# A change to a kernel

A Trainium2 kernel in Tile. Each change is traced through the code before it is run; then its result is given, and at the end why.

## The reference

~~~python
import jax, jax.numpy as jnp
from jax import lax
import numpy as np
D_MODEL = 1024
BATCH = 1
SEQ = 2048
DEPTH = 1
GRID_W = 64
NA_HEADS = 8
NA_HEAD_DIM = 64
D_ATTN = NA_HEADS * NA_HEAD_DIM
NA_KH = 8
NA_KW = 16
Q_BLOCK_W = 16
K_BLOCK_W = 2 * NA_KW
N_COL_BLOCKS = GRID_W // Q_BLOCK_W
CONV_CH = 512
CONV_K = 31
D_FF = 2816
FFN_CONV_K = 3
D_IN = 3 * D_ATTN + 2 * CONV_CH + 2 * D_MODEL
EPS = 1e-6
NEG = -1e30
kernel_name = "hybrid_natten_conformer_convffn_block"
def _rmsnorm(x, g):
    xf = x.astype(jnp.float32)
    y = xf * lax.rsqrt(jnp.mean(xf * xf, axis=-1, keepdims=True) + EPS)
    return (y * g.astype(jnp.float32)).astype(x.dtype)
def _layernorm(x, g, b):
    xf = x.astype(jnp.float32)
    mu = jnp.mean(xf, axis=-1, keepdims=True)
    var = jnp.mean(jnp.square(xf - mu), axis=-1, keepdims=True)
    y = (xf - mu) * lax.rsqrt(var + EPS)
    return (y * g.astype(jnp.float32) + b.astype(jnp.float32)).astype(x.dtype)
def _dwconv_centred(x, w, b):
    k = w.shape[0]
    pad = k // 2
    y = lax.conv_general_dilated(
        x, w[:, None, :].astype(x.dtype), window_strides=(1,), padding=[(pad, pad)],
        dimension_numbers=("NWC", "WIO", "NWC"), feature_group_count=x.shape[-1])
    return y + b.astype(x.dtype)
def _neighbourhood_attention(q, k, v, rpb):
    bsz, s, h, dh = q.shape
    rows = s // GRID_W
    kh = min(NA_KH, rows)
    scale = NA_HEAD_DIM ** -0.5
    qg = q.reshape(bsz, rows, GRID_W, h, dh)
    kg = k.reshape(bsz, rows, GRID_W, h, dh)
    vg = v.reshape(bsz, rows, GRID_W, h, dh)
    col = jnp.arange(GRID_W)
    col_start = jnp.clip(col - NA_KW // 2, 0, GRID_W - NA_KW)
    blk_start = jnp.minimum(col_start[jnp.arange(N_COL_BLOCKS) * Q_BLOCK_W],
                            GRID_W - K_BLOCK_W)
    key_col = blk_start[:, None] + jnp.arange(K_BLOCK_W)
    q_col = col.reshape(N_COL_BLOCKS, Q_BLOCK_W)
    cs = col_start.reshape(N_COL_BLOCKS, Q_BLOCK_W)
    kc = key_col[:, None, :]
    in_win = (kc >= cs[..., None]) & (kc < cs[..., None] + NA_KW)
    col_off = jnp.clip(kc - q_col[..., None] + NA_KW - 1, 0, 2 * NA_KW - 2)
    rpb_col = rpb.astype(jnp.float32)[:, :, col_off]
    mask = in_win[None, None, :, :, None, :]
    def one_row(r):
        rs = jnp.clip(r - kh // 2, 0, rows - kh)
        q_r = lax.dynamic_index_in_dim(qg, r, axis=1, keepdims=False)
        q_r = q_r.reshape(bsz, N_COL_BLOCKS, Q_BLOCK_W, h, dh)
        k_r = lax.dynamic_slice_in_dim(kg, rs, kh, axis=1)[:, :, key_col]
        v_r = lax.dynamic_slice_in_dim(vg, rs, kh, axis=1)[:, :, key_col]
        row_off = rs + jnp.arange(kh) - r + NA_KH - 1
        bias = jnp.take(rpb_col, row_off, axis=1).transpose(0, 2, 3, 1, 4)
        sc = jnp.einsum("bnqhd,bknjhd->bhnqkj", q_r, k_r).astype(jnp.float32) * scale
        sc = jnp.where(mask, sc + bias[None], NEG)
        p = jax.nn.softmax(sc.reshape(bsz, h, N_COL_BLOCKS, Q_BLOCK_W, kh * K_BLOCK_W), axis=-1)
        p = p.reshape(sc.shape).astype(v.dtype)
        o = jnp.einsum("bhnqkj,bknjhd->bnqhd", p, v_r)
        return o.reshape(bsz, GRID_W, h * dh)
    out = lax.map(one_row, jnp.arange(rows))
    return out.transpose(1, 0, 2, 3).reshape(bsz, s, h * dh)
def setup_inputs(seed: int = 0) -> dict:
    key = jax.random.key(seed)
    ks = jax.random.split(key, 20)
    n = jax.random.normal
    f32 = jnp.float32
    L = DEPTH
    return {
        "x": n(ks[0], (BATCH, SEQ, D_MODEL), f32),
        "norm1_g": 1.0 + 0.05 * n(ks[1], (L, D_MODEL), f32),
        "w_in": n(ks[2], (L, D_MODEL, D_IN), f32) * D_MODEL ** -0.5,
        "b_in": 0.01 * n(ks[3], (L, D_IN), f32),
        "rpb": 0.1 * n(ks[4], (L, NA_HEADS, 2 * NA_KH - 1, 2 * NA_KW - 1), f32),
        "w_na_out": n(ks[5], (L, D_ATTN, D_MODEL), f32) * D_ATTN ** -0.5,
        "conv_dw_w": n(ks[6], (L, CONV_K, CONV_CH), f32) * CONV_K ** -0.5,
        "conv_dw_b": 0.01 * n(ks[7], (L, CONV_CH), f32),
        "conv_ln_g": 1.0 + 0.05 * n(ks[8], (L, CONV_CH), f32),
        "conv_ln_b": 0.01 * n(ks[9], (L, CONV_CH), f32),
        "w_conv_out": n(ks[10], (L, CONV_CH, D_MODEL), f32) * CONV_CH ** -0.5,
        "w_out": n(ks[11], (L, D_MODEL, D_MODEL), f32) * D_MODEL ** -0.5,
        "norm2_g": 1.0 + 0.05 * n(ks[12], (L, D_MODEL), f32),
        "w_up": n(ks[13], (L, D_MODEL, 2 * D_FF), f32) * D_MODEL ** -0.5,
        "ffn_dw_w": n(ks[14], (L, FFN_CONV_K, 2 * D_FF), f32) * FFN_CONV_K ** -0.5,
        "ffn_dw_b": 0.01 * n(ks[15], (L, 2 * D_FF), f32),
        "w_down": n(ks[16], (L, D_FF, D_MODEL), f32) * D_FF ** -0.5,
        "norm_f_g": 1.0 + 0.05 * n(ks[17], (D_MODEL,), f32),
    }
def reference(x, norm1_g, w_in, b_in, rpb, w_na_out, conv_dw_w, conv_dw_b, conv_ln_g,
              conv_ln_b, w_conv_out, w_out, norm2_g, w_up, ffn_dw_w, ffn_dw_b, w_down,
              norm_f_g):
    bsz, s, _ = x.shape
    splits = np.cumsum([D_ATTN, D_ATTN, D_ATTN, CONV_CH, CONV_CH, D_MODEL]).tolist()
    for l in range(DEPTH):
        h = _rmsnorm(x, norm1_g[l])
        z = h @ w_in[l] + b_in[l]
        q, k, v, c_a, c_b, g_a, g_b = jnp.split(z, splits, axis=-1)
        qh = q.reshape(bsz, s, NA_HEADS, NA_HEAD_DIM)
        kh = k.reshape(bsz, s, NA_HEADS, NA_HEAD_DIM)
        vh = v.reshape(bsz, s, NA_HEADS, NA_HEAD_DIM)
        br_a = _neighbourhood_attention(qh, kh, vh, rpb[l]) @ w_na_out[l]
        u = c_a * jax.nn.sigmoid(c_b)
        u = _dwconv_centred(u, conv_dw_w[l], conv_dw_b[l])
        u = jax.nn.silu(_layernorm(u, conv_ln_g[l], conv_ln_b[l]))
        br_b = u @ w_conv_out[l]
        merged = jax.nn.sigmoid(g_a) * br_a + jax.nn.sigmoid(g_b) * br_b
        x = x + merged @ w_out[l]
        h2 = _rmsnorm(x, norm2_g[l])
        up = _dwconv_centred(h2 @ w_up[l], ffn_dw_w[l], ffn_dw_b[l])
        gate, val = jnp.split(up, 2, axis=-1)
        x = x + (jax.nn.gelu(gate, approximate=False) * val) @ w_down[l]
    return _rmsnorm(x, norm_f_g)
_drawn_inputs = setup_inputs
def setup_inputs(seed=0):
    import zlib
    import numpy as np
    out = dict(_drawn_inputs(seed))
    spreads = {}
    factors = {'b_in': 8.0,
     'rpb': 7.15,
     'conv_dw_b': 8.0,
     'conv_ln_g': 2.821,
     'conv_ln_b': 8.0,
     'ffn_dw_b': 7.514}
    for name, (base, spread) in spreads.items():
        noise = np.random.default_rng([zlib.crc32(name.encode()), seed]).standard_normal(out[name].shape)
        drawn = base * np.exp(spread * noise) if base else spread * noise
        out[name] = __import__('jax').numpy.asarray(drawn.astype(out[name].dtype))
    for name, factor in factors.items():
        out[name] = (out[name] * factor).astype(out[name].dtype)
    return out
~~~

## The kernel

This version passes the check below. Parts that the changes do not touch are left out, as marked.

~~~python
import itertools
from contextlib import ExitStack
import numpy as np
import concourse.bacc as _bacc
import concourse.bass as bass
import concourse.tile as tile
from concourse import mybir
from concourse.bass_utils import run_bass_kernel_spmd as _run
from concourse.masks import make_identity
F32 = mybir.dt.float32
F32R = mybir.dt.float32r
BF16 = mybir.dt.bfloat16
# ... lines 13 to 15 left out
PSUM = bass.MemoryType.PSUM
DRAM = bass.MemoryType.DRAM
S = 2048
D = 1024
KC = D // 128
HALF = 1024
# ... lines 22 to 24 left out
FF = 2816
NF = FF // 128
EPS = 1e-6
NEG = -1e30
BIG = 3.0e38
COL_START = (0, 8, 24, 32)
# ... lines 31 to 33 left out
BANKS = (
# ... lines 35 to 37 left out
    ((6, ((2, 3), (3, 1))), (7, ((3, 2),))),
)
C_BIN, C_G1, C_G2, C_DWB, C_LNG, C_LNB, C_FFB = 0, 36, 44, 52, 56, 60, 64
# ... lines 41 to 53 stand in the diff
        for q in range(16):
            cs = min(max(16 * n + q - 8, 0), 48)
# ... lines 56 to 59 left out
class Block:
    def __init__(self, tc, ctx, a):
        self.tc, self.nc, self.ctx, self.a = tc, tc.nc, ctx, a
    def T(self, shape, dtype=F32, name="t"):
        tag = self.tags.get(name, "e")
        return self.tp.tile(shape, dtype, name=name, tag=tag, bufs=self.bufs[tag])
    def split(self, hi, lo, src):
        self.nc.scalar.activation(hi, src, AF.Copy)
        self.nc.vector.tensor_tensor(lo, src, hi.bitcast(F32), op=ALU.subtract)
    def split_weights(self, raw):
        wh = self.wp.tile([128, 8, 128], F32R, name="wh", tag="wh")
        wl = self.wp.tile([128, 8, 128], F32R, name="wl", tag="wl")
        self.split(wh, wl, raw)
        return wh, wl
    def raw(self, *shape):
        return self.wp.tile(list(shape) or [128, 8, 128], F32, name="wraw", tag="wraw", bufs=NRAW)
    def col(self, base, i):
        return self.cols[:, base + i : base + i + 1]
    def rsqrt(self, y, v, t):
        nc = self.nc
        nc.vector.tensor_scalar(y.bitcast(I32), v.bitcast(I32), 1, None, ALU.arith_shift_right)
        nc.vector.tensor_scalar(y.bitcast(I32), y.bitcast(I32), -1.0, float(0x5F3759DF), ALU.mult, ALU.add)
        nc.vector.tensor_scalar(v, v, -0.5, None, ALU.mult)
        for _ in range(3):
            if y.shape[-1] == 1:
                nc.vector.scalar_tensor_tensor(t, y, y, v, ALU.mult, ALU.mult)
            else:
                nc.vector.tensor_tensor(t, y, y, op=ALU.mult)
                nc.vector.tensor_tensor(t, t, v, op=ALU.mult)
            nc.vector.scalar_tensor_tensor(y, t, 1.5, y, ALU.add, ALU.mult)
    def rstd(self, ms, n):
        v, r, t = [self.sp.tile([128, 1], F32, name=x, tag=x) for x in ("v", "r", "rt")]
# ... lines 92 to 99 stand in the diff
    def constants(self):
        nc, a = self.nc, self.a
        cp = self.cp
        self.ident = cp.tile([128, 128], F32, name="ident")
# ... lines 104 to 108 left out
        self.ones = cp.tile([128, 128], F32R, name="ones")
        one = self.T([128, 128], name="one")
# ... lines 111 to 117 left out
            ps = self.pp.tile([128, 512], F32, name="pt", tag="pt")
# ... lines 119 to 138 left out
    def bias_tables(self):
        nc, a = self.nc, self.a
        self.bd = self.dp.tile([HEADS, 3, 128, 1280], F32, name="bd")
        pad = self.dp.tile([8, 15, 64], F32, name="rpad")
# ... lines 143 to 148 stand in the diff
        nc.sync.dma_start(pad.rearrange("h r c -> (h r) c"), z)
        for q in range(16):
# ... lines 151 to 163 stand in the diff
            )
            nc.vector.tensor_copy(e[:, 7:15], f[:, 3:11])
# ... lines 166 to 175 left out
        for n in (2, 1, 0):
            for qr in range(8):
# ... lines 178 to 184 left out
                    put(n, qr, 896, 12, ev, 7 - qr)
                else:
# ... lines 187 to 197 stand in the diff
            g = self.col(gcol, kc)
            nc.scalar.activation(hi, ps[:, :n], AF.Copy, scale=g)
            nc.vector.scalar_tensor_tensor(lo, ps[:, :n], g, hi.bitcast(F32), ALU.mult, ALU.subtract)
            yield
    def x_tiles(self, t0, n, tile):
        xs = [tile() for _ in range(n)]
        for i, x in enumerate(xs):
# ... lines 205 to 211 stand in the diff
        yield from self.transposed(xs, C_G1, lambda kc: [X[kc][:, o + c : o + c + w] for o in (0, 512)])
    def matmuls(self, w, X):
        wh, wl = w
        ps = self.pp.tile([128, 512], F32, name="mm", tag="mm")
        mm = self.nc.tensor.matmul
        for kc in range(KC):
# ... lines 218 to 224 left out
    def w_in(self, chunk):
        raw = self.raw()
        w = self.a["w_in"][0].rearrange("(k p) c -> p k c", p=128)
        self.nc.sync.dma_start(raw, w[:, :, chunk * 128 : chunk * 128 + 128])
        return self.split_weights(raw)
    def piece(self, chunk, w, X, t0):
# ... lines 231 to 237 stand in the diff
            for b in range(2):
                yield from self.piece(i, w, X[b], half * HALF + b * 512)
    def pair(self, i, j, X, half):
# ... lines 241 to 260 left out
        hi = self.T([128, 4, 128], F32R, name="qh")
        lo = self.T([128, 4, 128], F32R, name="ql")
# ... lines 263 to 270 left out
        hi = self.T([128, 512], F32R, name="kh")
        lo = self.T([128, 512], F32R, name="kl")
        nc.scalar.activation(hi, ps, AF.Identity, bias=b)
# ... lines 274 to 277 left out
    def end_v(self, chunk, ps, t0):
        nc = self.nc
        v = self.T([128, 512], name="vT")
        nc.scalar.activation(v, ps, AF.Identity, bias=self.col(C_BIN, chunk))
        def rest():
            pt = self.pp.tile([128, 512], F32, name="pt", tag="s")
# ... lines 284 to 286 left out
            for j in range(2):
# ... lines 288 to 291 left out
                t = t0 + j * 256
                c = (chunk - 8) * 256
                nc.sync.dma_start(
# ... lines 295 to 300 stand in the diff
        t = self.T([128, 512], name="sig")
        nc.scalar.activation(t, ps, AF.Tanh, scale=0.5, bias=self.bhalf[:, chunk : chunk + 1])
        nc.vector.tensor_scalar(t, t, 0.5, 0.5, ALU.mult, ALU.add)
# ... lines 304 to 313 left out
        nc.scalar.activation(t, ps, AF.Tanh, scale=0.5, bias=self.bhalf[:, chunk : chunk + 1])
        i = chunk - 20
        nc.sync.dma_start(self.gs[i // 8, (i % 8) * 128 : (i % 8) * 128 + 128, t0 : t0 + 512], t)
    def conv(self, t0, n):
        nc = self.nc
        lo, hi = max(t0 - 15, 0), min(t0 + n + 15, S)
        off = lo - (t0 - 15)
        for i in range(4):
# ... lines 322 to 328 left out
            acc = self.cvp.tile([128, n], F32, name="acc", tag="acc")
# ... lines 330 to 336 left out
            yield
    def channel_mean(self, hi, lo):
        ps = self.pp.tile([128, 512], F32, name="pt", tag="pt")
# ... lines 340 to 414 stand in the diff
        if n == 0:
            if h % 2 == 0:
                state["att"] = P.tile([128, S], F32, name="att", tag="att", bufs=1)
# ... lines 418 to 430 left out
        return dict(state, h=h, n=n, probs=[])
    def att_scores(self, u):
        nc, P = self.nc, self.atp
        kv = u["ks"].rearrange("p (r c) -> p r c", c=64)
        q, bias, st = u["q"], u["bias"], COL_START[u["n"]]
        for rt in range(4):
# ... lines 437 to 446 left out
                )
            b0, bw = BIAS_COLS[rt]
# ... lines 449 to 499 stand in the diff
        nc.vector.tensor_tensor(
            att[mine].rearrange("p (r c) -> p r c", c=64)[:, :, n * 16 : n * 16 + 16],
            ot[mine].rearrange("p (r c) -> p r c", c=16),
# ... lines 503 to 509 stand in the diff
                hi = self.T([128, 512], F32R, name="ah")
                lo = self.T([128, 512], F32R, name="al")
                self.split(hi, lo, att[:, qd * 512 : qd * 512 + 512])
                for s, x in ((0, hi), (1, lo)):
                    nc.sync.dma_start(self.at[ch, qd, s, :], x.bitcast(F32))
    def flush(self):
# ... lines 516 to 534 stand in the diff
            return [[pool.tile([128, w], F32R, name="act", tag="act") for _ in range(KC)] for _ in range(2)]
        def drain(*gens):
            for g in gens:
                for _ in g:
# ... lines 539 to 545 stand in the diff
                X0 = acts(xp, 1024)
                first = self.pair(16, 12, X0, 0)
                h0 = self.hT(X0[0], 0, xs[0])
# ... lines 549 to 552 left out
                self.mix(itertools.islice(first, 95), (chain(h0, self.hT(X0[1], 0, xs[1])), 6 * MM_US))
                for _ in first:
                    pass
# ... lines 556 to 597 stand in the diff
                    t = self.ap.tile([128, 1028], F32R, name="act", tag="act")
                    nc.sync.dma_start(
# ... lines 600 to 622 stand in the diff
                nc.scalar.activation(m[:, 0:512], t[:, 0], AF.Copy, scale=0.5)
                nc.vector.scalar_tensor_tensor(
# ... lines 625 to 694 stand in the diff
            for kc in kcs:
                for x, y in ((0, 0), (0, 1), (1, 0)):
                    for b in range(3):
                        mm(
                            ps[:, b, 0:344],
                            w[x][:, kc],
                            H[kc][y][:, 342 * b : 342 * b + 344],
# ... lines 702 to 724 stand in the diff
                    c = self.fp.tile([128, 3, 342], F32, name=f"c{e}", tag=f"c{e}", bufs=2 - e)
                    tap = lambda k: self.fw[:, k * 2 * NF + ch : k * 2 * NF + ch + 1]
                    nc.scalar.activation(c, ps[:, :, 1:343], AF.Identity, scale=tap(1), bias=self.col(C_FFB, ch))
# ... lines 728 to 738 left out
        def down_group(j, G):
# ... lines 740 to 747 left out
            for tt in range(8):
                tok = slice(tt * 128, tt * 128 + 128)
                for nh in range(2):
                    c = slice(nh * 512, nh * 512 + 512)
                    ps = self.fps.tile([128, 512], F32, name="dn", tag="dn")
                    for e in range(2):
# ... lines 754 to 756 left out
                        mm(ps, gl[:, tok], wh[:, c], start=False, stop=e == 1)
                    nc.vector.tensor_tensor(acc[tt][:, c], ps, acc[tt][:, c], op=ALU.add)
# ... lines 759 to 771 stand in the diff
            k["reuse_waits"] = "tile"
        return self.tc.tile_pool(name=name, bufs=bufs, **k)
    def run(self):
        tc, nc, ctx = self.tc, self.nc, self.ctx
# ... lines 776 to 784 left out
        self.ys = dt("ys", [CC, S])
        self.cs = dt("cs", [CC, 4, 2, 512])
        self.at = dt("at", [512, 4, 2, 512])
# ... lines 788 to 798 stand in the diff
        with ExitStack() as c:
            self.pp = _Psum(pool(c, "psb", 1, space=PSUM), {"mm": 2, "s": 2, "pt": 2})
# ... lines 801 to 803 left out
        with ExitStack() as c:
            self.fp = pool(c, "f", 1)
            self.fps = pool(c, "fps", 2, space=PSUM)
            self.gf = self.fp.tile([128, D], F32, name="gf")
# ... lines 808 to 822 stand in the diff
]
def kernel(**inputs):
# ... lines 825 to 837 left out
~~~

## The check

Each version is built for the chip and then run in the instruction-level simulator with its race detector on. The run must end, and the outputs must be finite and agree with the reference within bounds. A version can fail by a data race, a semaphore race, a deadlock, NaN or inf, wrong values, a read of memory that it has not written, or a refusal by the build. The simulator fills memory that was never written with NaN and refuses most reads of bytes that still belong to an earlier tile. Tile gives a tile its slot at its first write; tiles of one tag take their slots in the order in which the code first writes them, while other ready work may be reordered; a deadlock over slots is found when the kernel is built. The race detector takes semaphore waits and drains, with what follows from them, as order. Queue order serves between TensorE's matmuls and transposes, except in the row-tile case below; on another engine it does not order a compute instruction's write after an earlier compute instruction's read, whatever the distance. It also counts as data races, when nothing orders them, two engines on one PSUM bank and 32-partition quadrant, reads included; two matmuls from different row tiles of one tiling mode into one bank and quadrant; and two Pool instructions in which different Q7 cores both read or both write the same 16 partitions, the cores being counted from each operand's start partition. A wait on an engine's compute instruction covers its earlier compute instructions. Most reads of SBUF or PSUM bytes last written under another tensor's name are refused, padding included.

## Change 1, to the kernel above

~~~diff
--- before.py
+++ after.py
@@ -41,13 +41,14 @@
 NACT = 16
 NRAW = 3
 MM_US = 0.216
-CV_A, ATT_P, LN_A = 3.4, 0.54, 2
+CV_A, CV_T, ATT_P, LN_A, LN_P = 3.4, 8.0, 0.52, 4, 9.0
+POOL_TT = (0, 2, 4, 6)
+E_A, AV_LAG, LN_B = 10, 2, 4.5
 _LN = ("y", "sq", "lt", "ch", "cl", "yh", "yl", "sh", "sl")
-TAGS_A = {n: "x" for n in (*_LN, "x", "re", "rt", "colsrc", "one")}
-BUFS_A = {"x": 5, "e": 6}
-TAGS_B = {"gt": "gt", "x": "x", "y": "y", "sq": "y", "lt": "y", "lv": "lv", "lr": "lr"}
-TAGS_B |= {n: "st" for n in ("h2", "ch", "cl", "yh", "yl", "sh", "sl")}
-BUFS_B = {"gt": 2, "x": 3, "y": 2, "lv": 1, "lr": 1, "st": 3}
+TAGS_A = {}
+BUFS_A = {"e": E_A}
+TAGS_B = {"gt": "gt", "x": "x", "lv": "lv", "lr": "lr", "h2": "h2"} | {n: "l" for n in _LN}
+BUFS_B = {"gt": 2, "x": 4, "l": 7, "lv": 1, "lr": 1, "h2": 4}
 def column_mask():
     m = np.full((HEADS, 16, 3, 32), NEG, np.float32)
     for n in (0, 1, 3):
@@ -92,8 +93,7 @@
         self.nc.vector.tensor_scalar(v, ms, 1.0 / n, EPS, ALU.mult, ALU.add)
         self.rsqrt(r, v, t)
         return r
-    def sumsq(self, x):
-        junk = self.sp.tile([128, D], BF16, name="junk", tag="junk", bufs=1)
+    def sumsq(self, x, junk):
         ms = self.sp.tile([128, 1], F32, name="ms", tag="ms")
         self.nc.scalar.activation(junk, x, AF.Square, accum_out=ms)
         return ms
@@ -143,6 +143,15 @@
         rtd = self.dp.tile([3, 16, 120, 32], F32, name="rtd")
         full = self.dp.tile([128, 3, 15, 32], F32, name="rfull")
         ext = self.dp.tile([128, 3, 23, 32], F32, name="rext")
+        pad3 = self.T([128, 48], name="zero")
+        nc.vector.memset(pad3, 0.0)
+        for c, w in ((0, 1), (S + 1, 3)):
+            for s in range(2):
+                nc.sync.dma_start(
+                    self.h2[s, :, :, c : c + w].rearrange("k p t -> p k t"),
+                    pad3[:, s * 24 : s * 24 + 8 * w].rearrange("p (k t) -> p k t", t=w),
+                )
+        yield
         z = self.T([120, 64], name="rz")
         nc.vector.memset(z, 0.0)
         nc.sync.dma_start(z[:, 16:47], a["rpb"].rearrange("o h r c -> (o h r) c"))
@@ -151,13 +160,17 @@
             nc.sync.dma_start(
                 rtd[:, q], bass.AP(pad.tensor, pad.offset + 15 - q, [[8, 3], [64, 120], [1, 32]])
             )
+            if q % 2:
+                yield
         m = self.T([128, 3, 32], name="rm")
         nc.sync.dma_start(m.rearrange("p n c -> p (n c)"), a["mask"])
         for n in range(3):
             f = self.T([128, 15, 32], name="rt")
             for h in range(HEADS):
                 nc.sync.dma_start(f[h * 16 : h * 16 + 16], rtd[n, :, h * 15 : h * 15 + 15, :])
-            e = self.T([128, 23, 32], name="re")
+                if h % 2:
+                    yield
+            e = self.xt.tile([128, 23, 32], F32, name="re", tag="xt")
             nc.vector.memset(e, NEG)
             nc.vector.scalar_tensor_tensor(
                 f, f, 8.0, m[:, n : n + 1, :].broadcast_to([128, 15, 32]), ALU.mult, ALU.add
@@ -187,11 +200,11 @@
                     put(n, qr, 896, 4, ev, 0)
                     put(n, qr, 1024, 8, fv, 7 - qr)
                 yield
-    def transposed(self, xs, gcol, dst):
+    def transposed(self, xs, gcol, dst, tags=("s", "pt")):
         nc = self.nc
         n = len(xs) * 128
         for kc in range(KC):
-            ps = self.pp.tile([128, 512], F32, name="pt", tag=("s", "pt")[kc % 2])
+            ps = self.pp.tile([128, 512], F32, name="pt", tag=tags[kc % 2])
             for i, x in enumerate(xs):
                 nc.tensor.transpose(ps[:, i * 128 : i * 128 + 128], x[:, kc * 128 : kc * 128 + 128], self.ident)
             hi, lo = dst(kc)
@@ -205,7 +218,8 @@
             self.nc.sync.dma_start(x, self.a["x"][0, t0 + i * 128 : t0 + i * 128 + 128, :])
         return xs
     def hT(self, X, c, xs):
-        rs = [self.rstd(self.sumsq(x), D) for x in xs]
+        junk = lambda: self.xt.tile([128, D], BF16, name="junk", tag="junk", bufs=1)
+        rs = [self.rstd(self.sumsq(x, junk()), D) for x in xs]
         for x, r in zip(xs, rs):
             self.nc.vector.tensor_scalar(x, x, r, None, ALU.mult)
         w = len(xs) * 128
@@ -231,7 +245,8 @@
         ps = yield from self.matmuls(w, X)
         kind = ("q", "k", "v", "a", "b")[chunk // 4] if chunk < 20 else "g"
         getattr(self, "end_" + kind)(chunk, ps, t0)
-        self.done.add((chunk, t0))
+        if kind != "v":
+            self.done.add((chunk, t0))
     def chunks(self, ids, X, half):
         for i in ids:
             w = self.w_in(i)
@@ -295,6 +310,7 @@
                     self.vs[t : t + 256, c : c + 256].rearrange("(t p) c -> p t c", p=128),
                     o.rearrange("p t h s c -> p t (h s c)").bitcast(F32),
                 )
+            self.done.add((chunk, t0))
         self.later.append(rest)
     def end_b(self, chunk, ps, t0):
         nc = self.nc
@@ -340,75 +356,81 @@
         for j, t in enumerate((hi, lo)):
             for c in range(4):
                 self.nc.tensor.matmul(
-                    ps[:, :256], self.ones, t[:, c], start=(j == 0 and c == 0), stop=(j == 1 and c == 3)
+                    ps[:, :128], self.ones, t[:, c], start=(j == 0 and c == 0), stop=(j == 1 and c == 3)
                 )
-        return ps
-    def layernorm(self, p):
+        return ps[:, 0:128]
+    def layernorm(self, p, ahead=False):
         nc = self.nc
-        t0 = p * 256
-        y = self.T([128, 4, 256], name="y")
-        nc.sync.dma_start(y, self.ys[:, t0 : t0 + 256].rearrange("(c p) t -> p c t", p=128))
-        yh = self.T([128, 4, 256], F32R, name="yh")
-        yl = self.T([128, 4, 256], F32R, name="yl")
+        T = lambda name, dt=F32: self.T([128, 4, 128], dt, name=name)
+        all4 = lambda x: x.rearrange("p (o t) -> p o t", o=1).broadcast_to([128, 4, 128])
+        def load(p):
+            y = self.Y[p] = T("y")
+            nc.sync.dma_start(y, self.ys[:, p * 128 : p * 128 + 128].rearrange("(c p) t -> p c t", p=128))
+        if p not in self.Y:
+            load(p)
+            yield
+        y = self.Y.pop(p)
+        yh, yl = T("yh", F32R), T("yl", F32R)
         self.split(yh, yl, y)
         yield
         mu = self.channel_mean(yh, yl)
-        nc.vector.tensor_tensor(
-            y, y, mu[:, 0:256].rearrange("p (o t) -> p o t", o=1).broadcast_to([128, 4, 256]), op=ALU.subtract
-        )
+        nc.vector.tensor_tensor(y, y, all4(mu), op=ALU.subtract)
         yield
-        sq = self.T([128, 4, 256], name="sq")
+        sq, sh, sl = T("sq"), T("sh", F32R), T("sl", F32R)
         nc.scalar.activation(sq, y, AF.Square)
-        sh = self.T([128, 4, 256], F32R, name="sh")
-        sl = self.T([128, 4, 256], F32R, name="sl")
         self.split(sh, sl, sq)
+        if ahead:
+            load(p + 1)
         yield
         var = self.channel_mean(sh, sl)
-        v = self.T([128, 2, 256], name="lv")
-        r = self.T([128, 1, 256], name="lr")
-        nc.vector.tensor_scalar(v[:, 0], var[:, 0:256], EPS, None, ALU.add)
-        self.rsqrt(r[:, 0], v[:, 0], v[:, 1])
-        nc.vector.tensor_tensor(
-            y, y, r.broadcast_to([128, 4, 256]), op=ALU.mult
-        )
+        v = self.T([128, 2, 128], name="lv")
+        r = self.T([128, 128], name="lr")
+        nc.vector.tensor_scalar(v[:, 0], var, EPS, None, ALU.add)
+        self.rsqrt(r, v[:, 0], v[:, 1])
+        nc.vector.tensor_tensor(y, y, all4(r), op=ALU.mult)
         for c in range(4):
             nc.vector.tensor_scalar(y[:, c], y[:, c], self.col(C_LNG, c), self.col(C_LNB, c), ALU.mult, ALU.add)
-        t = self.T([128, 4, 256], name="lt")
+        t = T("lt")
         nc.scalar.activation(t, y, AF.Tanh, scale=0.5)
         yield
         nc.vector.scalar_tensor_tensor(t, t, 1.0, y, ALU.add, ALU.mult)
-        hi = self.T([128, 4, 256], F32R, name="ch")
-        lo = self.T([128, 4, 256], F32R, name="cl")
+        hi, lo = T("ch", F32R), T("cl", F32R)
         nc.scalar.activation(hi, t, AF.Copy, scale=0.5)
         nc.vector.scalar_tensor_tensor(lo, t, 0.5, hi.bitcast(F32), ALU.mult, ALU.subtract)
-        qd, off = p // 2, (p % 2) * 256
+        qd, off = p // 4, p % 4 * 128
         for s, x in ((0, hi), (1, lo)):
             nc.sync.dma_start(
-                self.cs[:, qd, s, off : off + 256].rearrange("(c p) t -> p c t", p=128), x.bitcast(F32)
+                self.cs[:, qd, s, off : off + 128].rearrange("(c p) t -> p c t", p=128), x.bitcast(F32)
             )
         yield
     def attention(self):
         units = [(h, n) for h in range(HEADS) for n in range(4)]
-        state = {}
-        cur, scores = None, iter(())
+        state, todo = {}, []
+        cur = None
         for u in [*units, None]:
-            nxt = None
+            nxt, scores = None, iter(())
             if u:
                 need = {(c + u[0] // 2, t0) for c in (0, 4, 8) for t0 in range(0, S, 512)}
                 while not need <= self.done:
                     yield
-                self.flush()
                 nxt = self.att_loads(*u, state)
                 scores = self.att_scores(nxt)
                 yield
-            for k, _ in enumerate(self.att_values(cur) if cur else ()):
+            for bank in range(4 if cur else 0):
+                todo.append((cur, bank, *self.att_transpose(cur, bank)))
                 yield
-                if k in (1, 3, 5, 6):
-                    next(scores, None)
+                if len(todo) > AV_LAG:
+                    self.att_values(*todo.pop(0))
                     yield
+                for _ in scores:
+                    yield
+                    break
             for _ in scores:
                 yield
             cur = nxt
+        for t in todo:
+            self.att_values(*t)
+            yield
     def att_loads(self, h, n, state):
         nc, P = self.nc, self.atp
         rows = slice(h * 64, h * 64 + 64)
@@ -449,51 +471,48 @@
             t = P.tile([128, 512], F32, name="ts", tag="ts")
             mx = self.sp.tile([128, 1], F32, name="mx", tag="mx")
             nc.vector.tensor_tensor_reduce(t[:, :w], ps[:, :w], bias[:, b0 : b0 + bw], -0.125, BIG, ALU.add, ALU.min, mx)
-            p = P.tile([128, w], F32, name="p", tag=f"p{rt}", bufs=1)
+            p = P.tile([128, w], F32, name="p", tag=f"p{rt}")
             sm = self.sp.tile([128, 1], F32, name="sm", tag="sm")
             nc.scalar.activation(p, t[:, :w], AF.Exp, bias=mx, scale=-1.0, accum_out=sm)
             rc = self.sp.tile([128, 1], F32, name="rc", tag="rc")
             nc.vector.reciprocal(rc, sm)
-            nc.scalar.activation(p, p, AF.Copy, scale=rc)
+            nc.vector.tensor_scalar(p, p, rc, None, ALU.mult)
             u["probs"].append(p)
             yield
-    def att_values(self, u):
+    def att_transpose(self, u, bank):
+        nc, P = self.nc, self.atp
+        pt = self.pp.tile([128, 512], F32, name="pt", tag="pt")
+        parts = [x for _, ps in BANKS[bank] for x in ps]
+        for i, (rt, ch) in enumerate(parts):
+            nc.tensor.transpose(
+                pt[:, i * 128 : i * 128 + 128], u["probs"][rt][:, ch * 128 : ch * 128 + 128], self.ident
+            )
+        c = len(parts) * 128
+        ph = P.tile([128, 512], F32R, name="ph", tag="ph", bufs=AV_LAG + 1)
+        pl = P.tile([128, 512], F32R, name="pl", tag="pl", bufs=AV_LAG + 1)
+        self.split(ph[:, :c], pl[:, :c], pt[:, :c])
+        return ph, pl
+    def att_values(self, u, bank, ph, pl):
         nc, P = self.nc, self.atp
         h, n, v, att = u["h"], u["n"], u["v"], u["att"]
-        ot = self.pp.tile([128, 512], F32, name="ot", tag="ot")
-        def av(bank, ph, pl):
-            c = 0
-            for g, parts in bank:
-                q0, wq = parts[0][0] * 128, len(parts) * 128
-                for s, x in ((0, ph), (1, pl)):
-                    nc.tensor.matmul(
-                        ot[:, q0 : q0 + wq],
-                        v[:, g],
-                        x[:, c : c + wq],
-                        start=(g == 0 and s == 0),
-                        stop=(g == 7 and s == 1),
-                        skip_group_check=True,
-                    )
-                c += wq
-        todo = None
-        for bank in BANKS:
-            pt = self.pp.tile([128, 512], F32, name="pt", tag="pt")
-            c = 0
-            for g, parts in bank:
-                for rt, ch in parts:
-                    nc.tensor.transpose(
-                        pt[:, c : c + 128], u["probs"][rt][:, ch * 128 : ch * 128 + 128], self.ident
-                    )
-                    c += 128
-            ph = P.tile([128, 512], F32R, name="ph", tag="ph")
-            pl = P.tile([128, 512], F32R, name="pl", tag="pl")
-            self.split(ph[:, :c], pl[:, :c], pt[:, :c])
-            yield
-            if todo:
-                av(*todo)
-                yield
-            todo = (bank, ph, pl)
-        av(*todo)
+        if bank == 0:
+            u["ot"] = self.pp.tile([128, 512], F32, name="ot", tag="ot")
+        ot = u["ot"]
+        c = 0
+        for g, parts in BANKS[bank]:
+            q0, wq = parts[0][0] * 128, len(parts) * 128
+            for s, x in ((0, ph), (1, pl)):
+                nc.tensor.matmul(
+                    ot[:, q0 : q0 + wq],
+                    v[:, g],
+                    x[:, c : c + wq],
+                    start=(g == 0 and s == 0),
+                    stop=(g == 7 and s == 1),
+                    skip_group_check=True,
+                )
+            c += wq
+        if bank < 3:
+            return
         mine, other = (slice(0, 64), slice(64, 128)) if h % 2 == 0 else (slice(64, 128), slice(0, 64))
         tmp = P.tile([128, 512], F32, name="tmp", tag="ts")
         nc.scalar.activation(tmp[mine], ot[other], AF.Copy)
@@ -503,7 +522,6 @@
             tmp[mine].rearrange("p (r c) -> p r c", c=16),
             op=ALU.add,
         )
-        yield
         if h % 2 == 1 and n == 3:
             ch = slice((h // 2) * 128, (h // 2) * 128 + 128)
             for qd in range(4):
@@ -516,19 +534,20 @@
         while self.later:
             self.later.pop(0)()
     def mix(self, main, *sides):
-        due = [0.0] * len(sides)
+        self.sides = [[gen, period, 0.0] for gen, period in sides]
         for _ in main:
             if self.later and self.wait > 0:
                 self.wait -= 1
             elif self.later:
                 self.later.pop(0)()
                 self.wait = 12
-            for n, (gen, period) in enumerate(sides):
-                due[n] += MM_US
-                while due[n] >= period:
-                    due[n] -= period
-                    next(gen, None)
+            for side in self.sides:
+                side[2] += MM_US
+                while side[2] >= side[1]:
+                    side[2] -= side[1]
+                    next(side[0], None)
     def phase_a(self):
+        self.Y = {}
         self.later, self.wait, self.sig, self.done = [], 12, {}, set()
         chain = itertools.chain
         def acts(pool, w):
@@ -539,7 +558,7 @@
                     pass
             self.flush()
         with self.tc.manual_schedule(engines={mybir.EngineType.PE}):
-            with self.pool("x0", 16) as xp:
+            with self.pool("x0", 16) as xp, self.pool("xt", 4) as self.xt:
                 tile = lambda: self.ap.tile([128, 1028], F32, name="act", tag="act")[:, :D]
                 xs = [self.x_tiles(0, 4, tile)]
                 self.constants()
@@ -556,42 +575,41 @@
                 X1 = acts(self.ap, 1028)
                 def half1():
                     for t in range(0, 8, 2):
-                        xs = self.x_tiles(HALF + t * 128, 2, lambda: self.T([128, D], name="x"))
+                        xs = self.x_tiles(HALF + t * 128, 2, lambda: self.xt.tile([128, D], F32, name="x", tag="xt"))
                         yield from self.hT(X1[t // 4], t % 4 * 128, xs)
                 h1, bt = half1(), self.bias_tables()
                 self.mix(self.chunks((17, 13, 18, 14, 19, 15), X0, 0), (h1, 1.6))
                 drain(h1)
-                self.mix(self.chunks((16, 12, 17, 13, 18, 14, 19, 15), X1, 1), (bt, 3.0))
+                self.mix(self.chunks((16, 12, 17, 13, 18, 14, 19, 15), X1, 1), (bt, 6.0))
                 cv = chain(self.conv(0, 1024), self.conv(1024, 1024))
-                self.mix(self.chunks((*range(12), *range(20, 36)), X0, 0), (cv, CV_A), (bt, 3.0))
+                self.mix(self.chunks((*range(12), *range(20, 36)), X0, 0), (cv, CV_A), (bt, 6.0))
                 drain(bt)
             with self.pool("att", 2) as self.atp:
                 att = self.attention()
-                ln = (None for p in range(LN_A) for _ in self.layernorm(p))
+                ln = (None for p in range(LN_A) for _ in self.layernorm(p, p < LN_A - 1))
                 self.mix(self.chunks((0, 4, 8, 20), X1, 1), (cv, CV_A))
                 rest = (21, 22, 1, 5, 9, 23, 24, 25, 26, 2, 6, 10, 27, 28, 29, 3, 7, 11, 30, 31, 32, 33)
-                self.mix(self.chunks(rest, X1, 1), (att, ATT_P), (cv, 4.0), (ln, 12.0))
+                self.mix(self.chunks(rest, X1, 1), (att, ATT_P), (cv, CV_T), (ln, LN_P))
                 drain(att)
                 self.mix(self.pair(34, 35, X1, 1))
                 drain(cv, ln)
     def phase_b(self):
         nc, a = self.nc, self.a
         mm = nc.tensor.matmul
-        woh, wol = [], []
-        def load_wo():
-            w = a["w_out"][0].rearrange("(k p) c -> p k c", p=128)
-            for i in range(KC):
+        woh, wol, pre = [], [], {}
+        wna = a["w_na_out"][0].rearrange("(k p) c -> p k c", p=128)
+        wcv = a["w_conv_out"][0].rearrange("(k p) c -> p k c", p=128)
+        wo = a["w_out"][0].rearrange("(k p) c -> p k c", p=128)
+        def load_wo(n):
+            for i in range(len(woh), len(woh) + n):
                 raw = self.raw(128, D)
-                nc.sync.dma_start(raw, w[:, i, :])
+                nc.sync.dma_start(raw, wo[:, i, :])
                 hi = self.wop.tile([128, D], F32R, name="woh", tag=f"woh{i}")
                 lo = self.wop.tile([128, D], F32R, name="wol", tag=f"wol{i}")
                 self.split(hi, lo, raw)
                 woh.append(hi)
                 wol.append(lo)
-        wna = a["w_na_out"][0].rearrange("(k p) c -> p k c", p=128)
-        wcv = a["w_conv_out"][0].rearrange("(k p) c -> p k c", p=128)
-        ln = (None for p in range(LN_A, 8) for _ in self.layernorm(p))
-        for qd in range(4):
+        def load_z(qd):
             Z = []
             for src in (self.at, self.cs):
                 for kc in range(4):
@@ -600,23 +618,44 @@
                         t[:, :1024].bitcast(F32), src[kc * 128 : kc * 128 + 128, qd].rearrange("p s t -> p (s t)")
                     )
                     Z.append(t)
-            M = []
-            for d in range(8):
+            return Z
+        def load_w(i):
+            if i < 32:
+                c = slice(i % 8 * 128, i % 8 * 128 + 128)
                 raw = self.raw()
-                nc.sync.dma_start(raw[:, 0:4], wna[:, :, d * 128 : d * 128 + 128])
-                nc.sync.dma_start(raw[:, 4:8], wcv[:, :, d * 128 : d * 128 + 128])
-                wh, wl = self.split_weights(raw)
-                t = self.T([128, 2, 512], name="gt")
+                nc.sync.dma_start(raw[:, 0:4], wna[:, :, c])
+                nc.sync.dma_start(raw[:, 4:8], wcv[:, :, c])
+                pre["raw", i] = raw
+        def load_gate(i):
+            if i < 32:
+                qd, d = i // 8, i % 8
+                t = pre["gt", i] = self.T([128, 2, 512], name="gt")
                 nc.sync.dma_start(
                     t, self.gs[:, d * 128 : d * 128 + 128, qd * 512 : qd * 512 + 512].rearrange("a p t -> p a t")
                 )
+        def load_x(t):
+            if t < 16:
+                x = self.T([128, D], name="x")
+                nc.sync.dma_start(x, a["x"][0, t * 128 : t * 128 + 128, :])
+                pre["x", t] = x
+        def merged(qd, Z, M):
+            for d in range(8):
+                i = qd * 8 + d
+                load_w(i + 2)
+                if i + 1 < 32:
+                    pre["w", i + 1] = self.split_weights(pre.pop(("raw", i + 1)))
+                wh, wl = pre.pop(("w", i))
                 ps = self.pp.tile([128, 2, 512], F32, name="mm", tag="mm")
                 for br in range(2):
                     for k in range(4):
                         kc = br * 4 + k
                         mm(ps[:, br], wh[:, kc], Z[kc][:, 0:512], start=k == 0, stop=False)
+                        yield
                         mm(ps[:, br], wh[:, kc], Z[kc][:, 512:1024], start=False, stop=False)
+                        yield
                         mm(ps[:, br], wl[:, kc], Z[kc][:, 0:512], start=False, stop=k == 3)
+                        yield
+                t = pre.pop(("gt", i))
                 nc.vector.scalar_tensor_tensor(t, t, 1.0, ps, ALU.add, ALU.mult)
                 nc.vector.tensor_tensor(t[:, 0], t[:, 0], t[:, 1], op=ALU.add)
                 m = self.ap.tile([128, 1028], F32R, name="act", tag="act")
@@ -625,70 +664,100 @@
                     m[:, 512:1024], t[:, 0], 0.5, m[:, 0:512].bitcast(F32), ALU.mult, ALU.subtract
                 )
                 M.append(m)
-                if d < 5:
-                    next(ln, None)
-                    next(ln, None)
-                if qd == 0 and d == 0:
-                    load_wo()
-            for g in range(2):
-                xs = []
-                for i in range(2):
-                    tt = g * 2 + i
+                load_gate(i + 2)
+                if qd == 0:
+                    load_wo(1)
+        def main():
+            Z = load_z(0)
+            for i in range(2):
+                load_w(i)
+                load_gate(i)
+            pre["w", 0] = self.split_weights(pre.pop(("raw", 0)))
+            for qd in range(4):
+                M, xs = [], []
+                yield from merged(qd, Z, M)
+                if qd < 3:
+                    Z = load_z(qd + 1)
+                else:
+                    self.H = [self.h_pair(0, kc) for kc in range(3)]
+                load_x(qd * 4)
+                load_x(qd * 4 + 1)
+                for tt in range(4):
                     t0 = qd * 512 + tt * 128
-                    x = self.T([128, D], name="x")
-                    nc.sync.dma_start(x, a["x"][0, t0 : t0 + 128, :])
                     ps = self.pp.tile([128, 2, 512], F32, name="mm", tag="mm")
                     for kc in range(KC):
                         mh = M[kc][:, tt * 128 : tt * 128 + 128]
                         ml = M[kc][:, 512 + tt * 128 : 640 + tt * 128]
-                        for nh in range(2):
-                            c = slice(nh * 512, nh * 512 + 512)
-                            mm(ps[:, nh], mh, woh[kc][:, c], start=kc == 0, stop=False)
-                            mm(ps[:, nh], mh, wol[kc][:, c], start=False, stop=False)
-                        for nh in range(2):
-                            c = slice(nh * 512, nh * 512 + 512)
-                            mm(ps[:, nh], ml, woh[kc][:, c], start=False, stop=kc == KC - 1)
+                        for l, r in ((mh, woh), (mh, wol), (ml, woh)):
+                            for nh in range(2):
+                                mm(
+                                    ps[:, nh],
+                                    l,
+                                    r[kc][:, nh * 512 : nh * 512 + 512],
+                                    start=kc == 0 and l is mh and r is woh,
+                                    stop=kc == KC - 1 and l is ml,
+                                )
+                                yield
+                    x = pre.pop(("x", qd * 4 + tt))
                     nc.vector.tensor_tensor(x, ps.rearrange("p b t -> p (b t)"), x, op=ALU.add)
                     nc.sync.dma_start(self.x2[t0 : t0 + 128, :], x)
-                    r = self.rstd(self.sumsq(x), D)
-                    nc.vector.tensor_scalar(x, x, r, None, ALU.mult)
-                    xs.append(x)
-                st = []
-                def dst(kc):
-                    if kc % 4 == 0:
-                        st.append([self.T([128, 4, 256], F32R, name="h2") for _ in range(2)])
-                    return [t[:, kc % 4] for t in st[-1]]
-                for _ in self.transposed(xs, C_G2, dst):
-                    pass
-                t0 = qd * 512 + g * 256
-                for k in range(2):
-                    for s in range(2):
-                        nc.sync.dma_start(
-                            self.h2[s, k * 4 : k * 4 + 4, :, 1 + t0 : 257 + t0].rearrange("k p t -> p k t"),
-                            st[k][s].bitcast(F32),
-                        )
+                    r = self.rstd(self.sumsq(x, ps.rearrange("p b t -> p (b t)")), D)
+                    y = x
+                    if qd == 3 and tt >= 2:
+                        y = self.ap.tile([128, 1028], F32, name="act", tag="act")[:, :D]
+                    nc.vector.tensor_scalar(y, x, r, None, ALU.mult)
+                    xs.append(y)
+                    if tt < 2:
+                        load_x(qd * 4 + tt + 2)
+                    if tt == 1:
+                        self.sides.append([self.h2_tiles(xs[0:2], t0 - 128), 1.9, -4.0])
+                if qd < 3:
+                    self.sides.append([self.h2_tiles(xs[2:4], t0 - 128), 2.4, -4.0])
+            self.h2_rest = xs[2:4]
+        ln = (None for p in range(LN_A, 16) for _ in self.layernorm(p, p < 15))
+        self.mix(main(), (ln, LN_B))
+        for side in self.sides:
+            for _ in side[0]:
+                pass
+    def h2_tiles(self, xs, t0, n=2, tile=None):
+        st = []
+        def dst(kc):
+            if kc % n == 0:
+                st[:] = [tile(s) if tile else self.T([128, n, 256], F32R, name="h2") for s in "hl"]
+            return [t[:, kc % n] for t in st]
+        for kc, _ in enumerate(self.transposed(xs, C_G2, dst, ("s", "s"))):
+            if kc % n == n - 1:
+                for s in range(2):
+                    self.nc.sync.dma_start(
+                        self.h2[s, kc - n + 1 : kc + 1, :, 1 + t0 : 257 + t0].rearrange("k p t -> p k t"),
+                        st[s].bitcast(F32),
+                    )
+            yield
+    def h_pair(self, half, kc):
+        pair = []
+        for s in range(2):
+            t = self.ap.tile([128, 1028], F32R, name="act", tag="act")
+            c = half * HALF
+            self.h_load = self.nc.sync.dma_start(t.bitcast(F32), self.h2[s, kc, :, c : c + 1028])
+            pair.append(t)
+        return pair
     def phase_f(self, half):
         nc, a = self.nc, self.a
         mm = nc.tensor.matmul
         t0 = half * HALF
-        H = []
-        for kc in range(KC):
-            pair = []
-            for s in range(2):
-                t = self.ap.tile([128, 1028], F32R, name="act", tag="act")
-                if half == 0:
-                    nc.sync.dma_start(t[:, 1:1028].bitcast(F32), self.h2[s, kc, :, 1:1028])
-                    nc.vector.tensor_copy(t[:, 0:1], self.zero[:, 0:1])
-                else:
-                    nc.sync.dma_start(t[:, 0:1025].bitcast(F32), self.h2[s, kc, :, 1024:2049])
-                    nc.vector.tensor_copy(t[:, 1025:1028], self.zero)
-                pair.append(t)
-            H.append(pair)
+        H = self.H
+        self.H = []
+        def load_H(n):
+            while len(H) < n:
+                H.append(self.h_pair(half, len(H)))
+            return self.h_load
+        h_last = [load_H(8 if half else 6)]
         acc = []
-        for tt in range(8):
-            x = self.fp.tile([128, D], F32, name="acc", tag="acc", bufs=8)
-            nc.sync.dma_start(x, self.x2[t0 + tt * 128 : t0 + tt * 128 + 128, :])
-            acc.append(x)
+        def load_acc():
+            for tt in range(8):
+                x = self.fp.tile([128, D], F32, name="acc", tag="acc", bufs=8)
+                nc.sync.dma_start(x, self.x2[t0 + tt * 128 : t0 + tt * 128 + 128, :])
+                acc.append(x)
         up = a["w_up"][0].rearrange("(k p) c -> p k c", p=128)
         dn = a["w_down"][0].rearrange("(k p) c -> p k c", p=128)
         def up_mms(ps, w, kcs):
@@ -702,23 +771,39 @@
                             start=kc == 0 and x == 0 and y == 0,
                             stop=kc == KC - 1 and x == 1,
                         )
+        raws = []
+        def up_raw(n):
+            for i in range(len(raws), min(n, 2 * NF)):
+                raw = self.raw()
+                ch = i % 2 * NF + i // 2
+                nc.sync.dma_start(raw, up[:, :, ch * 128 : ch * 128 + 128])
+                raws.append(raw)
         def up_group(j):
             G = []
             for f in (2 * j, 2 * j + 1):
                 pw = []
                 for e in range(2):
                     ch = e * NF + f
-                    raw = self.raw()
-                    nc.sync.dma_start(raw, up[:, :, ch * 128 : ch * 128 + 128])
-                    w = self.split_weights(raw)
+                    up_raw(2 * f + e + 2)
+                    w = self.split_weights(raws[2 * f + e])
                     ps = self.fps.tile([128, 3, 512], F32, name="up", tag="up")
                     pw.append((ps, w))
                     if f or half:
                         up_mms(ps, w, range(KC))
                 if not (f or half):
-                    for k in (0, 4):
-                        for ps, w in pw:
-                            up_mms(ps, w, range(k, k + 4))
+                    for ps, w in pw:
+                        up_mms(ps, w, range(0, 3))
+                    self.pp = _Psum(self.fps, {"s": 2, "pt": 2}, "dn")
+                    tile = lambda s: self.fp.tile([128, HALF], F32R, name="g" + s, tag="g" + s, bufs=4).rearrange(
+                        "p (k t) -> p k t", k=4
+                    )
+                    for _ in self.h2_tiles(self.h2_rest, S - 256, 4, tile):
+                        pass
+                    h_last.append(load_H(8))
+                    for ps, w in pw:
+                        up_mms(ps, w, range(3, 6))
+                    for ps, w in pw:
+                        up_mms(ps, w, range(6, 8))
                 conv = []
                 for e in range(2):
                     ch, ps = e * NF + f, pw[e][0]
@@ -759,13 +844,21 @@
         last = None
         for j in range(NF // 2):
             G = up_group(j)
+            if j == 0:
+                with self.tc.issue_after(h_last[-1].ins):
+                    load_acc()
             if last:
                 down_group(j - 1, last)
             last = G
         down_group(NF // 2 - 1, last)
         for tt in range(8):
-            r = self.rstd(self.sumsq(acc[tt]), D)
-            nc.vector.scalar_tensor_tensor(acc[tt], acc[tt], r, self.gf, ALU.mult, ALU.mult)
+            junk = self.fp.tile([128, D], BF16, name="junk", tag="junk")
+            r = self.rstd(self.sumsq(acc[tt], junk), D)
+            if half and tt in POOL_TT:
+                nc.scalar.activation(acc[tt], acc[tt], AF.Copy, scale=r)
+                nc.gpsimd.tensor_tensor(acc[tt], acc[tt], self.gf, op=ALU.mult)
+            else:
+                nc.vector.scalar_tensor_tensor(acc[tt], acc[tt], r, self.gf, ALU.mult, ALU.mult)
             nc.sync.dma_start(a["out"][0, t0 + tt * 128 : t0 + tt * 128 + 128, :], acc[tt])
     def pool(self, name, bufs, **k):
         if k.get("space") != DRAM:
@@ -788,11 +881,11 @@
         self.x2 = dt("x2", [S, D])
         self.h2 = dt("h2", [2, 8, 128, S + 4])
         self.cp = pool(ctx, "const", 1)
-        self.sp = pool(ctx, "small", 6)
+        self.sp = pool(ctx, "small", 5)
         self.wp = pool(ctx, "w", 2)
         self.ap = pool(ctx, "act", NACT)
         with ExitStack() as c:
-            self.pp = _Psum(pool(c, "psa", 1, space=PSUM), {"mm": 3, "s": 2, "pt": 2, "ot": 1})
+            self.pp = _Psum(pool(c, "psa", 1, space=PSUM), {"mm": 2, "s": 2, "pt": 2, "ot": 2})
             self.tp, self.tags, self.bufs = pool(c, "ta", 1), TAGS_A, BUFS_A
             self.cvp = pool(c, "conv", 1)
             self.phase_a()
@@ -808,15 +901,13 @@
             nc.sync.dma_start(
                 self.gf, self.a["norm_f_g"].rearrange("(o d) -> o d", o=1).broadcast_to([128, D])
             )
-            self.zero = self.fp.tile([128, 3], F32, name="zero")
-            nc.vector.memset(self.zero, 0.0)
             for half in range(2):
                 self.phase_f(half)
 class _Psum:
-    def __init__(self, pool, bufs):
-        self._tile, self._bufs = pool.tile, bufs
+    def __init__(self, pool, bufs, tag=None):
+        self._pool, self._bufs, self._tag = pool, bufs, tag
     def tile(self, shape, dtype, name, tag):
-        return self._tile(shape, dtype, name=name, tag=tag, bufs=self._bufs[tag])
+        return self._pool.tile(shape, dtype, name=self._tag or name, tag=self._tag or tag, bufs=self._bufs[tag])
 _INS = [
     "x", "norm1_g", "w_in", "b_in", "rpb", "w_na_out", "conv_dw_w", "conv_dw_b", "conv_ln_g", "conv_ln_b",
     "w_conv_out", "w_out", "norm2_g", "w_up", "ffn_dw_w", "ffn_dw_b", "w_down", "norm_f_g",
~~~

### Trace

1. Inventory, in diff order.
 - Constants: phase A puts every `self.T` tile under tag `e` (10 slots). Phase B gets tags `l` 7, `x` 4, `h2` 4 and `gt` 2. `LN_A=4`, `LN_B=4.5`.
 - `sumsq` takes its junk destination as an argument.
 - `bias_tables` writes zero columns of `h2` in DRAM, adds yields, and moves `re` to pool `xt`.
 - `transposed` gets `tags`; `done` for v moves into `rest`.
 - `layernorm` works on 128 tokens, with `self.Y` as a prefetch store.
 - Attention is split into `att_transpose` and `att_values` with a lag of 2. PSUM becomes mm 2, s 2, pt 2, ot 2.
 - `mix` keeps `self.sides`, which can grow.
 - Phase B becomes a generator `main` beside `ln`, with prefetched weights, gates, x and Z.
 - `h2_tiles` and `h_pair` are new. Phase F prefetches H and raws, and loads acc only after `up_group(0)`. The tail uses Pool for some tiles.
 - `small` goes from 6 to 5; `_Psum` gets a tag override.

2. PSUM sums. Phase A has 2+2+2+2 = 8 banks. Phase B has mm 2 x 2 banks + 2 + 2 = 8. Phase F has `up` 2 x 3 + `dn` 2 = 8, and the override sends the late transposes into `dn`. All fit.

3. Zero columns of `h2`. With c=0, w=1, slices `pad3[:, 0:8]` and `24:32` are 8 elements each. With c=2049, w=3 they are 24 each, inside 48. Columns 0 and 2049..2051 are therefore written, and the width is S+4 = 2052. `h_pair` reads 0..1027 for half 0 and 1024..2051 for half 1. The replaced `tensor_copy` of zeros is covered by those DMAs.

4. Attention accumulation. `todo` reaches 3 entries before a pop, and `ph`/`pl` have `AV_LAG + 1` = 3 slots. The fourth split can wait for matmuls on bank 0, which are issued before it: append 3, pop 1, then the next transpose. `u["ot"]` is made at bank 0 and used through bank 3 in FIFO order. `probs` have two slots per `rt`, for the current and next unit. This closes.

5. Phase B `act` slots (16). Z takes 8 and M takes 8. After `merged`, Z's readers are issued and the next Z takes its 8. In quarter 3, M 8 + H 6 + the two `y` tiles = 16. Phase F adds 6 in M's place, then 4 more after `h2_tiles(self.h2_rest, ...)` has read the `y` tiles. This closes.

6. Raw slots (3). At d, raws i+1 and i+2 are pending, i+1 is split, then `load_wo(1)` takes one more. Two are live at once. `wh`/`wl` hold i and i+1 in two slots. This closes.

7. Side generator for `h2`. It starts at -4.0 with period 1.9. Its eighth step comes at (4 + 15.2)/0.216, about matmul 89 of the 96 in tt 2 and 3. So tokens 1024..1279 are stored before `h_pair(0, kc)` reads columns up to 1027. Narrow, but ordered.

8. `sumsq(x, ps...)`: ScalarE writes fp32 into the two PSUM banks after VectorE has read them. The Trainium skill's PSUM page allows 4-byte ScalarE writes, and x itself carries the dependency. Legal.

9. Question: who writes `cs` before `load_z` reads it? `layernorm(p)` writes `self.cs[:, qd, s, off : off + 128]` with `qd, off = p // 4, p % 4 * 128`. Quarter 0 needs p = 0..3 and quarter 1 needs p = 4..7. Phase A runs `for p in range(LN_A)`, that is p = 0..3, and drains it with `drain(cv, ln)`. So `load_z(0)` is safe.

10. Quarter 1. Phase B has `ln = (None for p in range(LN_A, 16) ...)`, starting at p=4, with period 4.5. `main` does `yield from merged(qd, Z, M)` and then, at once, `if qd < 3: Z = load_z(qd + 1)`. `merged` yields 3 x 4 x 2 = 24 times per d, so 192 times for 8 d. The side's due is 192 x 0.216 = 41.47, and 41.47/4.5 gives 9 steps.

11. Steps needed. One `layernorm` yields after the split, after the subtraction, after the squares, after the tanh and after the stores: 5. The extra load yield occurs only when `p not in self.Y`, which holds for p=4. Thus p=4 takes 6 steps and p=5..7 take 5 each, 21 in all. After 9 steps p=4 is stored and p=5 is only past its squares. `load_z(1)` reads `src[kc * 128 : ..., qd]` for all 512 tokens of both `s`. Columns 128..511 of `cs[:, 1]` have no writer at that point.

12. Can reordering rescue this? Dependencies follow the order in which instructions are traced. Stores for p=5..7 are traced after the load, so they are ordered behind it as writes after a read. No RAW edge exists. The removed code called `next(ln, None)` twice for d < 5, 10 steps a quarter, and loaded Z at the start of the next quarter. Two 256-token norms of 5 yields each were then complete. The new early `load_z` has lost that.

13. Later quarters. Before `load_z(2)` there are 192+192+192 = 576 yields, 124.4/4.5 = 27 steps, while p up to 11 needs 41. Before `load_z(3)` there are 960 yields, 46 steps against 61. Both are short too. No side other than `ln` calls `layernorm`, and the final loop over `self.sides` runs only after `main` ends. The fault is the same on every schedule.

14. Remaining places. `up_raw` index i gives `ch = i % 2 * NF + i // 2`, equal to e*NF+f. H for half 1 is loaded after `h2_rest` was stored. The Pool multiply takes SBUF operands only. `LN_A` against conv progress in phase A depends on conv's yields, which are left out. The `gh`/`gl` tags' other users are left out too.

15. Weighing. The certain fault is `load_z(1)` reading `cs` quarter 1, columns 128..511, in DRAM that nothing has written yet. It would hold NaN and spread through the branch matmuls, but the read itself comes first. The forecast is a read of never-written memory, with NaN as the alternative name for the same fault.

Verdict before the run: it reads memory that it has not written, or goes out of bounds (chance of passing: 4 in 100).

### Result

The version produced NaN or inf.

~~~text
NonfiniteError: cs_64 has 98304 nan elements, 75%
~~~

## Trying a fix

Steps 9 to 13 found it. 98304 NaN at 75% means 131072 elements: one `load_z` read of 128 x 2 x 512, with columns 128..511 unwritten, as steps 11 and 12 derive. `LN_B` must let all 21 steps precede `load_z(1)`, and keep the early load.

~~~diff
--- before.py
+++ after.py
@@ -44,5 +44,5 @@
 CV_A, CV_T, ATT_P, LN_A, LN_P = 3.4, 8.0, 0.52, 4, 9.0
 POOL_TT = (0, 2, 4, 6)
-E_A, AV_LAG, LN_B = 10, 2, 4.5
+E_A, AV_LAG, LN_B = 10, 2, 1.8
 _LN = ("y", "sq", "lt", "ch", "cl", "yh", "yl", "sh", "sl")
 TAGS_A = {}
~~~

192 yields give 41.47, and 41.47/1.8 is 23 steps against the 21 needed. All 61 steps end by about yield 509, before `load_z(2)` at 576 and `load_z(3)` at 960. The slots of tag `l` and the PSUM tag `pt` serve only `ln` in phase B, so no new slot deadlock is expected. The main risk is a fault later in phase B or F that the NaN hid. Chance of passing: 77 in 100.

The patched version passed the check.

The run confirms the patch as a cure in the simulator (it was not run on a chip): with `LN_B` 1.8, all 21 steps precede `load_z(1)`, and the later loads have their stores too. Of the change only the wide spacing of the norms is given up; they end by about yield 509, inside the first two quarters of 384 yields. The order still rests on a count, 23 steps against 21, so stepping `ln` before `load_z` until the quarter's stores are traced would be firmer.

## Why change 1 failed

The deciding rule is that a store traced after a load cannot feed it, since the dependency runs from the load to the store. The order therefore rests on how many steps of `ln` have run when `main` reaches `load_z`. Before the change, ten fixed `next(ln, None)` calls a quarter finished two 256-token norms ahead of the next quarter's load. A chip would take whatever bytes DRAM held, so it would be harmed too (not run).

The trace in hindsight. Right cause, wrong report: step 15 forecast a report of never-written memory, and the check reported the NaN values in `cs`. Steps 10 and 11 decided it. Step 7's "Narrow, but ordered" is false in its first word: the eighth step falls at yield 89, while `h_pair` comes only after 96 + 192 = 288 yields. Step 12's "The new early `load_z` has lost that" is false as the cause: the ten old calls all came at `d < 5`, before the place where the early load now stands, so the early load alone would lose nothing. Even at the start of the next quarter, after 192 + 192 = 384 yields, 82.9/4.5 gives 18 steps, still short of 21, so the slower pace alone would leave columns 384..511 unwritten. The patched version's pass shows no fault in the phase F slots, the Pool multiply, or what step 14 left open on left-out lines.

To carry over. When a change moves a DRAM load earlier or changes the pace of its producer, count the producer's steps completed before each load. A later store in trace order cannot feed it.
